# A change to a kernel

A Trainium2 kernel in raw Bass. Each change is traced through the code before it is run; then its result is given, and at the end why.

## The inputs

From the reference program:

~~~python
D_MODEL = 1024
BATCH = 1
SEQ = 512
DEPTH = 2
DEC_BATCH = 8
DEC_SEQ = 8
PAST_LEN = 4096
PAGE_SIZE = 128
D_MIX = D_MODEL
D_HALF = D_MIX // 2
LRU_HEADS = 8
LRU_HEAD_DIM = D_HALF // LRU_HEADS
LRU_CONV = 4
RG_C = 8.0
SC_CONV = 3
FFN_CONV = 3
D_FF = 2816
N_IN = 5 * D_HALF
EPS = 1e-6
kernel_name = "hybrid_rglru_shortconv_convffn_step"
_drawn_inputs = setup_inputs
def setup_inputs(seed: int = 0) -> dict:
    key = jax.random.key(seed)
    ks = iter(jax.random.split(key, 40))
    nrm = lambda shape, s: jax.random.normal(next(ks), shape, jnp.float32) * s
    d = {}
    d["x_prompt"] = nrm((BATCH, SEQ, D_MODEL), 1.0)
    d["x_sample"] = nrm((DEC_BATCH, DEC_SEQ, D_MODEL), 1.0)
    d["c_prompt"] = nrm((BATCH, D_MODEL), 1.0)
    d["c_sample"] = nrm((DEC_BATCH, D_MODEL), 1.0)
    d["state_lru_h"] = nrm((DEPTH, DEC_BATCH, D_HALF), 0.5)
    d["state_lru_conv"] = nrm((DEPTH, DEC_BATCH, LRU_CONV - 1, D_HALF), 0.5)
    d["state_sc_conv"] = nrm((DEPTH, DEC_BATCH, SC_CONV - 1, D_HALF), 0.5)
    d["state_ffn_conv"] = nrm((DEPTH, DEC_BATCH, FFN_CONV - 1, D_FF), 0.5)
    d["w_ada"] = nrm((DEPTH, D_MODEL, 6 * D_MODEL), 0.5 * D_MODEL ** -0.5)
    d["b_ada"] = nrm((DEPTH, 6 * D_MODEL), 0.01)
    d["norm1_g"] = 1.0 + nrm((DEPTH, D_MODEL), 0.01)
    d["norm2_g"] = 1.0 + nrm((DEPTH, D_MODEL), 0.01)
    d["w_in"] = nrm((DEPTH, D_MODEL, N_IN), D_MODEL ** -0.5)
    d["lru_conv_w"] = nrm((DEPTH, LRU_CONV, D_HALF), LRU_CONV ** -0.5)
    d["lru_conv_b"] = nrm((DEPTH, D_HALF), 0.01)
    d["lru_wa"] = nrm((DEPTH, LRU_HEADS, LRU_HEAD_DIM, LRU_HEAD_DIM), LRU_HEAD_DIM ** -0.5)
    d["lru_ba"] = nrm((DEPTH, D_HALF), 0.01)
    d["lru_wx"] = nrm((DEPTH, LRU_HEADS, LRU_HEAD_DIM, LRU_HEAD_DIM), LRU_HEAD_DIM ** -0.5)
    d["lru_bx"] = nrm((DEPTH, D_HALF), 0.01)
    u = jax.random.uniform(next(ks), (DEPTH, D_HALF), jnp.float32, 0.9, 0.999)
    a0 = u ** (1.0 / RG_C)
    d["lru_lambda"] = jnp.log(a0) - jnp.log1p(-a0)
    d["sc_conv_w"] = nrm((DEPTH, SC_CONV, D_HALF), SC_CONV ** -0.5)
    d["w_out"] = nrm((DEPTH, D_MIX, D_MODEL), D_MIX ** -0.5)
    d["ffn_w_up"] = nrm((DEPTH, D_MODEL, 2 * D_FF), D_MODEL ** -0.5)
    d["ffn_conv_w"] = nrm((DEPTH, FFN_CONV, D_FF), FFN_CONV ** -0.5)
    d["ffn_w_down"] = nrm((DEPTH, D_FF, D_MODEL), D_FF ** -0.5)
    d["final_g"] = 1.0 + nrm((D_MODEL,), 0.01)
    return d
def setup_inputs(seed=0):
    import zlib
    import numpy as np
    out = dict(_drawn_inputs(seed))
    spreads = {}
    factors = {'norm1_g': 3.772,
     'norm2_g': 26.719,
     'lru_ba': 43.319,
     'lru_bx': 30.467,
     'final_g': 31.062,
     'lru_conv_b': 4.554}
    for name, (base, spread) in spreads.items():
        noise = np.random.default_rng([zlib.crc32(name.encode()), seed]).standard_normal(out[name].shape)
        drawn = base * np.exp(spread * noise) if base else spread * noise
        out[name] = __import__('jax').numpy.asarray(drawn.astype(out[name].dtype))
    for name, factor in factors.items():
        out[name] = (out[name] * factor).astype(out[name].dtype)
    return out
~~~

## The kernel

This version passes the check below. Parts that the changes do not touch are left out, as marked.

~~~python
import math
from contextlib import ExitStack
import concourse.bass as bass
from concourse import mybir
F32 = mybir.dt.float32
F32R = mybir.dt.float32r
ALU = mybir.AluOpType
ACT = mybir.ActivationFunctionType
P = 128
EPS = 1e-6
RG_C = 8.0
def hybrid_trunk_kernel(nc, a, o):
    L, D = a["w_ada"].shape[:2]
    SEQ = a["x_prompt"].shape[1]
    NB, TS = a["x_sample"].shape[:2]
# ... lines 16 to 18 left out
    KX, KH, KF = D // P, DH // P, DFF // P
    HALF = (SEQ + NB * TS) // 2
# ... lines 21 to 23 left out
    ROW = 320
    PADS = 3
    SB0, SW = PADS + SEQ, PADS + TS
    PADW = SB0 + NB * SW
    NJ = 1 + NB
    GROUPS = [KF - 16, 8, 8]
    NST_ = NB * TS
    assert (L, KX, KH, KF, HALF, NJ) == (2, 8, 4, 22, 288, 9)
    V_BADA, V_N1, V_N2, V_CW, V_CB, V_BA, V_BX, V_LAM, V_SW = 0, 48, 56, 64, 80, 84, 88, 92, 96
    V_FW, V_SH, V_SLC, V_SSC, V_SF, V_SP, V_NSP, VN = 108, 174, 206, 302, 366, 718, 722, 726
    VT = [(0, 108, 4, 0), (1, 98, 4, 108), (2, 96, 4, 206), (3, 64, 4, 302),
          (4, 128, 5, 0), (5, 128, 5, 128), (6, 96, 5, 256)]
    N_LCS, N_SCS, N_HS, N_LCP, N_SCP, N_HP, N_FP, N_FS, NN = 0, 96, 160, 192, 204, 212, 216, 260, 612
    NST = [(0, 96), (96, 96), (192, 68), (260, 128), (388, 128), (516, 96)]
    NSO = [("lru_conv_s", 0, 0, 96, 0), ("sc_conv_s", 1, 0, 64, 0), ("lru_h_s", 1, 64, 32, 0),
           ("lru_conv_p", 2, 0, 12, 0), ("sc_conv_p", 2, 12, 8, 0), ("lru_h_p", 2, 20, 4, 0),
           ("ffn_conv_p", 2, 24, 44, 0), ("ffn_conv_s", 3, 0, 128, 0), ("ffn_conv_s", 4, 0, 128, 128),
           ("ffn_conv_s", 5, 0, 96, 256)]
# ... lines 42 to 49 stand in the diff
            at = place[0]
            place[0] = at + (4 * math.prod(shape[1:]) + 31) // 32 * 32
            return nc.alloc_sbuf_tensor_at(name, shape, dt, offset=at)
        def over(at, name, shape):
            return nc.alloc_sbuf_tensor_at(name, shape, F32, offset=at)
        def sem(name):
            return ctx.enter_context(nc.semaphore(name))
        X = sb("X", [P, KX, 2, HALF])
# ... lines 58 to 63 stand in the diff
        NL = wide("norm_lo")[:, :, :, 0:HALF]
# ... lines 65 to 70 stand in the diff
        WH = sb("w_hi", [P, 2, 8, 256], F32R)
        WL = sb("w_lo", [P, 2, 8, 256], F32R)
        AW = sb("ada_w", [P, 2048])
        CT = sb("silu_c", [P, KX, 32])
        VEC = sb("vec", [P, L, VN])
        GS = sb("gain", [P, KX, NJ])
        ADS = sb("ada_rows", [P, 512])
        BLK = sb("gate_w", [P, 2, KH, P])
        IDN = sb("ident", [P, P])
        AVG = sb("avg", [P, P])
# ... lines 81 to 83 left out
        ONE = over(place[0], "ones", [P, P])
        NS = sb("new_states", [P, NN])
        SMALL = sb("small", [P, 160])
        XTMP = sb("x_tmp", [P, 2, NST_])
        SEL = sb("fold", [P, NJ])
        WORK = sb("work", [P, 15 * PADW])
# ... lines 90 to 94 left out
        TR, TI, TT = wk(10), wk(11), wk(12)
# ... lines 96 to 102 left out
        SQX = [NHF[:, j * D:(j + 1) * D] for j in range(4)] + [AW[:, 0:D], AW[:, D:2 * D]]
        T1 = [wk(3)[:, 0:TOK], wk(5)[:, 0:TOK]]
        T1_HEAD = [wk(0)[:, 0:TOK], wk(1)[:, 0:TOK]]
# ... lines 106 to 111 stand in the diff
        X_ORDER = [0, 1, 4, 2, 3, 5]
        def vrow(l, i):
            return i if l else (13 if i == 0 else 6 + i)
        YROW = [RAW[:, i // 2].rearrange("p k n -> p (k n)")[:, (i % 2) * D:(i % 2 + 1) * D] for i in range(4)] \
            + [AW[:, 0:D], AW[:, D:2 * D]]
        PS = ctx.enter_context(nc.psum_tensor("ps", [P, 8, 512], F32))
        B_R, B_I, B_MISC, B_ADA = 4, 5, 6, 7
# ... lines 119 to 131 stand in the diff
            return t[:, 0:TOK].rearrange("p (h n) -> p h n", h=2)
        def pr(t3):
            return t3[:, :, 0:HP]
        def sm(t3):
            return t3[:, :, HP:HALF].rearrange("p h (b t) -> p h b t", t=TS)
        def pp(t):
            return t[:, PADS:SB0].rearrange("p (h n) -> p h n", h=2)
        def spad(t):
            return t[:, SB0:PADW].rearrange("p (b n) -> p b n", b=NB)
# ... lines 141 to 163 left out
        Y_BANK = [6, 4, 6, 0, 4, 6]
        tile_done = sem("tile_done")
        half_done, norm_p = sem("half_done"), sem("norm_p")
        half_free = [sem("half_free0"), sem("half_free1")]
        hi_half, lo_half = sem("hi_half"), sem("lo_half")
        psum_free = [sem("psum_free0"), sem("psum_free1")]
# ... lines 170 to 176 stand in the diff
        conv_out, gelu_out = sem("conv_out"), sem("gelu_out")
        lru_prod, prod_hi, mid_ready = sem("lru_prod"), sem("prod_hi"), sem("mid_ready")
        norm_f, norm_hi, norm_ready = sem("norm_f"), sem("norm_hi_ready"), sem("norm_ready")
        x_ready, sq_ready, acc_ready = sem("x_ready"), sem("sq_ready"), sem("acc_ready")
        stat_done, std_ready, diag_ready, rs_done = sem("stat_done"), sem("std_ready"), sem("diag_ready"), sem("rs_done")
        ns_ready, ns_rows, ns_out, ns_stored = sem("ns_ready"), sem("ns_rows"), sem("ns_out"), sem("ns_stored")
        dve_step, act_step, pool_step = sem("dve_step"), sem("act_step"), sem("pool_step")
        c_in, ident_ready = sem("c_in"), sem("ident_ready")
        x_in = [sem(f"x_in{i}") for i in range(6)]
        c_cols, c_sig, c_ready, v_cols, v_ready = sem("c_cols"), sem("c_sig"), sem("c_ready"), sem("v_cols"), sem("v_ready")
        x_cols, lam_e = sem("x_cols"), sem("lam_e")
        x_moved = sem("x_moved")
        fg_in, y_cols, y_rows, y_out = sem("fg_in"), sem("y_cols"), sem("y_rows"), sem("y_out")
        first_full = [sem(f"first_full{b}") for b in range(4)]
        first_used, first_rows, first_cols, first_mod = sem("first_used"), sem("first_rows"), sem("first_cols"), sem("first_mod")
        head_hi, head_lo, rs_copied, lam_ready = sem("head_hi"), sem("head_lo"), sem("rs_copied"), sem("lam_ready")
        v_first, v_in = sem("v_first"), [sem(f"v_in{l}") for l in range(L)]
# ... lines 194 to 201 stand in the diff
            return l * (TL // 2) + t // 2 + 2
# ... lines 203 to 287 left out
        def _(pool):
            pool.sem_inc(ns_stored, 1)
            nc.gpsimd.memset(IDN[:], 0.0).then_inc(pool_step, 1)
            pool.wait_ge(pool_step, 1)
            nc.gpsimd.affine_select(out=IDN[:], in_=IDN[:], compare_op=ALU.not_equal, fill=1.0, base=0,
                                    pattern=[[-1, P]], channel_multiplier=1).then_inc(ident_ready, 1)
            nc.gpsimd.memset(ONE[:], 1.0).then_inc(ident_ready, 1)
# ... lines 295 to 306 stand in the diff
                vectors(pool, l, slice(None), v_in[l])
            for l in range(L):
                pool.wait_ge(gate_done, l * 8 + 1)
                for m, w in enumerate(("lru_wa", "lru_wx")):
# ... lines 311 to 319 stand in the diff
                    dst = dst.rearrange("o b (c p) -> (o b c) p", p=P) if len(dst.shape) == 3 else \
# ... lines 321 to 325 left out
        def _(pe):
            T = nc.tensor
            pe.sem_inc(tile_done, 4)
            pe.sem_inc(ada_slices, KX + 1)
# ... lines 330 to 332 left out
            def chunk(i, s, k, hs, xh, xl, start, stop):
                r, c = i // 2, (i % 2) * P
                for h in hs:
# ... lines 336 to 338 left out
                    last = T.matmul(out, WH[:, r, k, c:c + P], xl[:, k, h, :], start=False, stop=stop)
                return last
            def tile(pair, i, xh, xl, order, ready=None, reads=1):
                if i % 2 == 0:
                    pe.wait_ge(lo_done, pair + (i // 2 + 3))
                pe.wait_ge(psum_free[i % 2], pair + (i // 2 + reads))
                if ready is None:
                    for h in range(2):
                        for j, k in enumerate(order):
                            last = chunk(i, i % 2, k, (h,), xh, xl, j == 0, j == len(order) - 1)
                else:
                    for j, k in enumerate(order):
                        pe.wait_ge(ready[0], ready[1] + (j + 1))
                        last = chunk(i, i % 2, k, (0, 1), xh, xl, j == 0, j == len(order) - 1)
                last.then_inc(tile_done, 1)
# ... lines 354 to 358 left out
            def half_tiles_of_last_four(pair, m, after):
                for h in range(2):
                    for i in range(4):
                        if h == 0 and i % 2 == 0:
                            pe.wait_ge(lo_done, pair + (i // 2 + 3))
                        if i < 2:
                            pe.wait_ge(psum_free[i], pair + 1)
                        elif h == 0:
                            pe.wait_ge(half_free[i % 2], m * 2 - 3)
                        else:
                            pe.wait_ge(psum_free[i % 2], pair + 2)
                        for k in range(KX):
                            last = half_chunk(i, i % 2, k, h, MH, ML)
                            if k == KX - 1:
                                last.then_inc(tile_done if h else half_done, 1)
                            after(h, i, k)
            def first_quad(pair, m, after, last_bank):
                for h in range(2):
                    for tiles in ((0, 1), (2, 3)):
                        for k in range(KX):
                            if tiles[0] == 0 and k % 2 == 0:
                                pe.wait_ge(norm_ready, m * 8 - 8 + h * 4 + k // 2 + 1)
                            if h == 0 and k == 0:
                                pe.wait_ge(*((lo_half, m) if tiles[0] else (lo_done, pair + 3)))
                            if h == 0 and k == KX // 2 and tiles[0]:
                                pe.wait_ge(lo_done, pair + 4)
                            for i in tiles:
                                if k == 0 and i < 2:
                                    pe.wait_ge(*((psum_free[i], pair + 1) if h else (half_free[i], m * 2 - 2)))
                                if k == 0 and i == 3 and h == 1 and last_bank is not None:
                                    pe.wait_ge(*last_bank)
                                last = half_chunk(i, i, k, h, NH, NL)
# ... lines 391 to 402 stand in the diff
                    pe.wait_ge(first_rows, b)
                for r in range(2):
                    for g in range(4):
                        last = T.matmul(PS[32 * g:32 * g + 32, B_ADA, :], CT[:, 4 * r + g, :],
                                        FIRST[b % 2][:, 4 * r + g].rearrange("p j n -> p (j n)"),
                                        start=(r == 0), stop=(r == 1))
                last.then_inc(first_used, 1)
            def first_turn(b):
# ... lines 411 to 413 left out
                for q in range(4):
                    last = T.matmul(PS[:, B_MISC, 16 * q:16 * q + NJ], ADS[:, q * P:(q + 1) * P], SEL[:], start=True, stop=True)
                last.then_inc(first_cols, 1)
            def ada_turn(m):
                pe.wait_ge(ada_rows_ready, m)
                for q in range(4):
                    last = T.transpose(PS[:, B_MISC, q * P:(q + 1) * P], ADS[:, q * P:(q + 1) * P], IDN[:])
                last.then_inc(ada_cols_done, 1)
            def norm_stats(m, h):
                pe.wait_ge(acc_ready, m * 2 + (h - 1))
                for t0, w, c in half_tiles(h):
                    last = T.matmul(stat_bank(m, h)[0:w, c:c + 1], acc_of(h)[:, t0:t0 + w], AVG[:, 0:1],
# ... lines 426 to 430 left out
            def norm_spread(m, h):
                pe.wait_ge(diag_ready, h + 1)
                for t0, w, c in half_tiles(h):
                    last = T.matmul(PS[:, B_R + h, t0:t0 + w], ONE[0:w, :], DIAG0[0:w, c, 0:w],
# ... lines 435 to 506 left out
            for i, n, b, c in VT[1:]:
                last = T.transpose(PS[:, b + 2, c:c + n], VROW[0:n, vrow(0, i), :], IDN[0:n, 0:n])
            last.then_inc(v_cols, 1)
            first_three(7)
            pe.wait_ge(v_ready, 3)
            for k in range(KX):
                for h in range(2):
                    last = half_chunk(3, 3, k, h, NH, NL)
            last.then_inc(tile_done, 1)
            def y_part(j, ks):
                i, h, t0, w = token_tiles()[Y_ORDER[j]]
                for k in ks:
                    last = T.transpose(PS[0:w, Y_BANK[j] + k // 4, (k % 4) * P:(k % 4 + 1) * P], X[:, k, h, t0:t0 + w], IDN[:])
                return last
# ... lines 521 to 551 stand in the diff
                        for i, n, b, c in VT:
                            last = T.transpose(PS[:, b, c:c + n], VROW[0:n, vrow(1, i), :], IDN[0:n, 0:n])
                        last.then_inc(v_cols, 1)
                    if t in (9, 11, 13, 15):
# ... lines 556 to 558 left out
                        pe.wait_ge(xc_ready, l * 4 + (c + 1))
# ... lines 560 to 567 stand in the diff
                                rows, out = block_of(q), block_of(q ^ m)
                                T.matmul(PS[out, B_GATE[q], :], BLK[rows, m, c, q * HD:(q + 1) * HD], XC[c][rows, PADS:SB0],
                                         start=True, stop=True)
                        for m in range(2):
                            T.matmul(PS[:, B_MISC, m * NST_:(m + 1) * NST_], BLK[:, m, c, :],
                                     spad(XC[c])[:, :, PADS:SW], start=True, stop=True).then_inc(gate_done, 1)
# ... lines 574 to 579 left out
                def norm_in_quad(m):
                    def after(h, i, k):
                        if (h, i, k) == (0, 0, KX - 2):
# ... lines 583 to 616 stand in the diff
                    half_tiles_of_last_four(l * PL + T_DN[2] // 2 + 2, l * 2 + 3, between)
                    first_quad((l + 1) * PL, l * 2 + 3, norm_in_quad(l * 2 + 3), None)
# ... lines 619 to 642 left out
        def _(act):
# ... lines 644 to 665 left out
            def ada_rows(m):
                act.wait_ge(ada_slices, m * 8 + 1)
                act.wait_ge(ada_cols_done, m - 1)
                A(ADS[:], PS[:, B_ADA, :], ACT.Copy).then_inc(ada_rows_ready, 1)
# ... lines 670 to 677 left out
            def square(e, i):
# ... lines 679 to 681 left out
                else:
                    h = (i - 4) // 4
                    A(halves(SQ[i % 2])[:, h], X[:, 4 + i % 4, h], ACT.Square).then_inc(sq_ready, 1)
            def norm_round(m, sh, j):
# ... lines 686 to 688 left out
                if j >= 2:
                    act.wait_ge(norm_ready, n - 1)
                for e in range(2):
                    k = 2 * p + e
                    ins = A(f[:, e, 0:HP], t[:, e, 0:HP], ACT.Identity, scale=GS[:, k, 0:1], bias=mod_row(sh + k)[:, 0:1])
                ins.then_inc(norm_p, 1)
# ... lines 695 to 701 stand in the diff
                root_mean(m, 0)
                square(e, 8)
                norm_round(m, sh, 0)
                split(*split0)
                square(e, 9)
                norm_round(m, sh, 1)
                norm_round(m, sh, 2)
                square(e, 10)
                norm_round(m, sh, 3)
# ... lines 711 to 717 stand in the diff
            act.wait_ge(c_cols, 1)
            A(SMALL[:, 0:72], PS[:, B_MISC, 0:72], ACT.Sigmoid).then_inc(c_sig, 1)
# ... lines 720 to 760 left out
            for l in range(L):
# ... lines 762 to 786 left out
                def gates(c):
# ... lines 788 to 792 left out
                    for m, (row, v) in enumerate(((TR, V_BA), (TI, V_BX))):
# ... lines 794 to 797 left out
                        A(spad(row)[:, :, PADS:SW], PS[:, B_MISC, m * NST_:(m + 1) * NST_].rearrange("p (b t) -> p b t", t=TS),
                          ACT.Sigmoid, bias=bias).then_inc(gate_read, 1)
                    act.wait_ge(gate_read, l * 8 + (2 * c + 2))
                    A(TT[:, PADS:], TR[:, PADS:], ACT.Tanh, scale=VEC[:, l, V_SP + c:V_SP + c + 1])
                    A(TR[:, PADS:], TR[:, PADS:], ACT.Exp, scale=VEC[:, l, V_NSP + c:V_NSP + c + 1]).then_inc(lru_act, 1)
                def root(c):
                    act.wait_ge(m2_ready, l * 4 + (c + 1))
                    A(TT[:, PADS:], TT[:, PADS:], ACT.Sqrt).then_inc(lru_act, 1)
                def sc_round(c):
                    act.wait_ge(psum_free[c % 2], read(l, T_BS + c))
                    A(MH[:, 4 + c], halves(HID[c % 2]), ACT.Copy).then_inc(prod_hi, 1)
# ... lines 809 to 822 stand in the diff
                root(2)
# ... lines 824 to 828 left out
                for c in range(KH):
                    act.wait_ge(tile_done, done(l, T_GL + c))
                    if c >= 2:
                        act.wait_ge(lru_prod, l * 4 + (c - 1))
                    A(CIN[c % 2][:, PADS:PADS + TOK].rearrange("p (h n) -> p h n", h=2), slot(c % 2),
                      ACT.Gelu_apprx_tanh).then_inc(psum_free[c % 2], 1)
# ... lines 835 to 855 stand in the diff
                        split(l, T_UP[g] // 2 + 1, q)
                    for e in range(2):
                        act.wait_ge(tile_done, l * TL + q * 4 + (T_UP[g] + e + 5))
                        A(pp(CIN[e]), pr(slot(e)), ACT.Copy)
                        A(sp4(CIN[e]), sm(slot(e)), ACT.Copy).then_inc(psum_free[e], 1)
                    split(l, T_UP[g] // 2 + 2, q)
                    for e in range(2):
                        act.wait_ge(conv_out, l * KF + q * 2 + (made + e + 1))
                        A(GE[e][:, PADS:], UC[e][:, PADS:], ACT.Gelu_apprx_tanh).then_inc(gelu_out, 1)
                    for e in range(2):
                        act.wait_ge(psum_free[e], l * PL + q * 2 + (T_UP[g] // 2 + 3))
                        A(MH[:, bass.ds(q * 2 + e, 1)].rearrange("p o h n -> p (o h) n"), halves(HID[e]), ACT.Copy)\
                            .then_inc(prod_hi, 1)
                made = 0
                for g, K in enumerate(GROUPS):
# ... lines 871 to 873 left out
                        up_quad(0, 0, 0, 2)
# ... lines 875 to 884 stand in the diff
                            square(l * 2 + 1, m)
                            if m % 2:
                                split(l, nd + 2 + m // 2)
                        act.wait_ge(ns_rows, l + 1)
                        for i, (c0, n) in enumerate(NST):
# ... lines 890 to 896 stand in the diff
            std(L * 2 + 1, 0)
# ... lines 898 to 901 left out
        def _(dve):
# ... lines 903 to 929 left out
            def modulation(m, c0, bias):
                dve.wait_ge(ada_cols_done, m)
                out = mod_rows(c0, 16).rearrange("p (g q) j -> p g q j", g=4)
                src = PS[:, B_MISC, :].rearrange("p (q g j) -> p g q j", q=4, g=4)[:, :, :, 0:NJ]
                b = bias.rearrange("p (g q u) -> p g q u", g=4, u=1).broadcast_to([P, 4, 4, NJ])
                V.tensor_tensor(out, src, b, ALU.add).then_inc(mod_ready, 1)
            def gains(l, c0, v):
                step(V.tensor_scalar(GS[:], mod_rows(c0, KX), 1.0, None, ALU.add))
                g = VEC[:, l, v:v + KX].rearrange("p (k u) -> p k u", u=1).broadcast_to([P, KX, NJ])
                step(V.tensor_tensor(GS[:], GS[:], g, ALU.mult))
# ... lines 940 to 989 left out
            def residual(wait, s, xm, mod, free, signal=None):
                dve.wait_ge(tile_done, wait)
                V.scalar_tensor_tensor(out=pr(xm), in0=pr(slot(s)), scalar=mod(0, 1), in1=pr(xm),
                                       op0=ALU.mult, op1=ALU.add)
                tmp = XTMP[:, s].rearrange("p (h b t) -> p h b t", h=2, t=TS)
                V.tensor_tensor(tmp, sm(slot(s)), perseq(mod(1, NJ)), ALU.mult).then_inc(psum_free[s], 1)
                dve.wait_ge(psum_free[s], free)
                ins = V.tensor_tensor(sm(xm), sm(xm), tmp, ALU.add)
                if signal is None:
                    step(ins)
                else:
                    ins.then_inc(signal, 1)
# ... lines 1002 to 1031 left out
            def end_and_norm(l, e, t, c, split0, split1, sh):
                m = e + 2
                end_of_first_half(l, e, t, c)
                def fill(p):
                    if p == 0:
                        half_residual(l, e, t, c, 9)
                    if p == 1:
                        split(*split0)
                    if p == 2:
                        sum_square(e, 8)
                        sum_square(e, 9)
                        half_residual(l, e, t, c, 10)
                    if p == 3:
                        half_residual(l, e, t, c, 11)
                        sum_square(e, 10)
                normalise(m, sh, 0, fill)
                sum_square(e, 11)
                split_half(m, *split1, 0)
                split_half(m, *split1, 1)
                inverse_root(m, 1)
                normalise(m, sh, 1, lambda p: None)
# ... lines 1053 to 1132 left out
            def softplus():
# ... lines 1134 to 1146 left out
                for l in range(L):
                    sp, nsp = VEC[:, l, V_SP:V_SP + 4], VEC[:, l, V_NSP:V_NSP + 4]
                    m0, q0 = M0[:, 4 * l:4 * l + 4], Q[:, 4 * l:4 * l + 4]
                    step(V.tensor_scalar(m0, VEC[:, l, V_LAM:V_LAM + 4], -1.0, 0.0, ALU.mult, ALU.max))
                    step(V.scalar_tensor_tensor(out=m0, in0=q0, scalar=2.0, in1=m0, op0=ALU.mult, op1=ALU.add))
                    V.tensor_scalar(sp, m0, RG_C, None, ALU.mult).then_inc(lam_ready, 1)
                    V.tensor_scalar(nsp, m0, -RG_C, None, ALU.mult).then_inc(lam_ready, 1)
            for l in range(L):
                split(l, 2)
                slc = VEC[:, l, V_SLC:V_SLC + 96].rearrange("p (b k c) -> p b k c", k=3, c=KH)
                nlcs = NS[:, N_LCS:N_LCS + 96].rearrange("p (b k c) -> p b k c", k=3, c=KH)
                nlcp = NS[:, N_LCP:N_LCP + 12].rearrange("p (k c) -> p k c", c=KH)
                for c in range(KH):
                    row, s = CIN[c % 2], c % 2
                    step(V.tensor_copy(spad(row)[:, :, 0:3], slc[:, :, :, c]))
                    dve.wait_ge(psum_free[s], read(l, c))
# ... lines 1163 to 1232 left out
                sc_product(0)
# ... lines 1234 to 1241 stand in the diff
                sc_conv(2)
# ... lines 1243 to 1250 stand in the diff
                sc_product(3)
# ... lines 1252 to 1255 left out
                for c in range(KH):
                    s = c % 2
                    dve.wait_ge(psum_free[s], read(l, T_GL + c))
# ... lines 1259 to 1263 left out
                    low(ML[:, c], halves(HID[s]), MH[:, c], mid_ready)
                split(l, 11)
                for m in range(4):
# ... lines 1267 to 1275 stand in the diff
                        split(l, 12 + m // 2)
                end_and_norm(l, l * 2, T_WOUT, MOD_G1, (l, T_UP[0] // 2), (l, T_UP[0] // 2 + 1), MOD_SH2)
                ssf = VEC[:, l, V_SF:V_SF + 352].rearrange("p (b k m) -> p b k m", k=2, m=KF)
                nfs = NS[:, N_FS:N_FS + 352].rearrange("p (b k m) -> p b k m", k=2, m=KF)
                nfp = NS[:, N_FP:N_FP + 44].rearrange("p (k m) -> p k m", m=KF)
                def up_quad(g, q, made, v_slot):
                    if v_slot == 0:
                        split(l, T_UP[g] // 2 + 1, q)
                    for e in range(2):
# ... lines 1285 to 1287 left out
                        dve.wait_ge(psum_free[e], l * PL + q * 2 + (T_UP[g] // 2 + 2))
# ... lines 1289 to 1302 left out
                made = 0
                for g, K in enumerate(GROUPS):
                    base, at, first = step.base, step.n, 0
                    if g == 0:
                        up_quad(0, 0, 0, 2)
                        first = 1
                        assert step.n == at + UP_STEPS
                    with dve.Fori(first, K // 2) as q:
                        step.base, step.n = base + at + q * UP_STEPS, 0
# ... lines 1312 to 1319 stand in the diff
                        with dve.Fori(0, 2) as q:
                            step.base, step.n = base + at + q * 4, 0
                            for e in range(4):
                                if e % 2 == 0:
# ... lines 1324 to 1349 stand in the diff
                dve.wait_ge(y_cols, j + 1)
                V.scalar_tensor_tensor(out=YROW[i][0:w].rearrange("p (b n) -> p b n", b=2),
                                       in0=PS[0:w, Y_BANK[j]:Y_BANK[j] + 2, :],
# ... lines 1353 to 1359 stand in the diff
            half_residual(*end, 9)
# ... lines 1361 to 1378 left out
def kernel(**inputs):
# ... lines 1380 to 1387 left out
    L, DB, _, DH = inputs["state_lru_conv"].shape
# ... lines 1389 to 1397 left out
~~~

## The check

Each version is built for the chip and then run in the instruction-level simulator with its race detector on. The run must end, and the outputs must be finite and agree with the reference within bounds. A version can fail by a data race, a semaphore race, a deadlock, NaN or inf, wrong values, a read of memory that it has not written, or a refusal by the build. The simulator fills memory that was never written with NaN and refuses most reads of bytes that still belong to an earlier tile. The race detector takes semaphore waits and drains, with what follows from them, as order. Queue order serves between TensorE's matmuls and transposes, except in the row-tile case below; on another engine it does not order a compute instruction's write after an earlier compute instruction's read, whatever the distance. It also counts as data races, when nothing orders them, two engines on one PSUM bank and 32-partition quadrant, reads included; two matmuls from different row tiles of one tiling mode into one bank and quadrant; and two Pool instructions in which different Q7 cores both read or both write the same 16 partitions, the cores being counted from each operand's start partition. A wait on an engine's compute instruction covers its earlier compute instructions. Most reads of SBUF or PSUM bytes last written under another tensor's name are refused, padding included.

## Change 1, to the kernel above

~~~diff
--- before.py
+++ after.py
@@ -42,8 +42,8 @@
     T_CS, T_HS, T_BS, T_GL, T_WOUT = 4, 8, 12, 16, 20
     T_UP, T_DN = [28, 48, 72], [40, 64, 88]
     TL, PL = 96, 48
-    MOD_SH1, MOD_G1, MOD_SH2, MOD_SC2, MOD_G2 = 0, 16, 24, 32, 40
-    MOD_SC1 = 8
+    MOD_SH1, MOD_SC1, MOD_G1, MOD_SH2 = 0, 8, 16, 24
+    MOD_SC2, MOD_G2 = (32, 48), (40, 56)
     with ExitStack() as ctx:
         place = [16512]
         def sb(name, shape, dt=F32):
@@ -58,6 +58,7 @@
         assert place[0] % 256 == 128
         def wide(name):
             return sb(name, [P, KX, 2, ROW], F32R)
+        MODN = over(place[0], "mod_next", [P, 2 * KX, ROW])
         NHB = wide("norm_hi")
         NH = NHB[:, :, :, 0:HALF]
         MODS = over(place[0], "mod", [P, 2 * KX, ROW])
@@ -65,6 +66,7 @@
         at_mid = place[0]
         MH = wide("mid_hi")[:, :, :, 0:HALF]
         ML = wide("mid_lo")[:, :, :, 0:HALF]
+        AW_MID = [over(at_mid + i * 8 * KX * ROW, f"ada_w_mid{i}", [P, 2048]) for i in range(2)]
         FIRST = [over(at_mid + b * 8 * KX * 256, f"ada_first{b}", [P, KX, 2, 256]) for b in range(2)]
         RAW = sb("w_raw", [P, 2, 8, 256])
         assert place[0] % 256 == 128
@@ -106,6 +108,8 @@
         DIAG0 = WORK[:, 13 * PADW:13 * PADW + 6 * P].rearrange("p (i n) -> p i n", i=6)
         RS = [wk(4)[:, 0:HALF], wk(10)[:, 0:HALF]]
         NSR = WORK[:, 7 * PADW:7 * PADW + 6 * P].rearrange("p (i n) -> p i n", i=6)
+        AW_WORK = [WORK[:, 6 * PADW + i * 2048:6 * PADW + (i + 1) * 2048] for i in range(2)]
+        assert 6 * PADW + 2 * 2048 <= 13 * PADW
         FGB = WORK[:, 0:D]
         XROW = WORK[:, 0:6 * D].rearrange("p (a n) -> p a n", a=6)
         VROW = WORK[:, 6 * D:6 * D + 15 * P].rearrange("p (a n) -> p a n", a=15)
@@ -119,13 +123,14 @@
         B_GATE = [B_R, B_I]
         def mod_rows(c, n):
             s, r = divmod(c, 2 * KX)
-            return MODS[:, r:r + n, HALF + NJ * s:HALF + NJ * (s + 1)]
+            t, at = (MODS, HALF + NJ * s) if s < 3 else (MODN, HALF)
+            return t[:, r:r + n, at:at + NJ]
         def mod_row(c, q=None):
             s, r = divmod(c, 2 * KX)
-            at = HALF + NJ * s
+            t, at = (MODS, HALF + NJ * s) if s < 3 else (MODN, HALF)
             if q is None:
-                return MODS[:, r, at:at + NJ]
-            return MODS[:, bass.ds(q + r, 1), at:at + NJ].rearrange("p o j -> p (o j)")
+                return t[:, r, at:at + NJ]
+            return t[:, bass.ds(q + r, 1), at:at + NJ].rearrange("p o j -> p (o j)")
         def block_of(q):
             return slice(q * HD, (q + 1) * HD)
         def halves(t):
@@ -170,7 +175,7 @@
         raw_full = [sem("raw_full0"), sem("raw_full1")]
         raw_rows = [sem("raw_rows0"), sem("raw_rows1")]
         hi_done, lo_done = sem("hi_done"), sem("lo_done")
-        ada_w_full, ada_slices = sem("ada_w_full"), sem("ada_slices")
+        ada_w_full, ada_slices = [sem(f"ada_w_full{b}") for b in range(3)], sem("ada_slices")
         ada_rows_ready, ada_cols_done, mod_ready = sem("ada_rows_ready"), sem("ada_cols_done"), sem("mod_ready")
         blk_full, gate_done, gate_read, xc_ready = sem("blk_full"), sem("gate_done"), sem("gate_read"), sem("xc_ready")
         lru_act, m2_ready, scan_ready = sem("lru_act"), sem("m2_ready"), sem("scan_ready")
@@ -194,8 +199,18 @@
         t1_ready, ns_read = sem("t1_ready"), sem("ns_read")
         NVEC, NFIRST = 16, 9
         block = ctx.enter_context(nc.Block())
-        def ada_rounds(l):
-            return ((l, 1), (l, 2), (l + 1, 0))[:3 if l < L - 1 else 2]
+        ADA_ROUNDS = ((0, 1), (0, 2), (1, 0), (1, 1), (1, 2))
+        EARLY = {6: (0, 1, 2), 8: (3, 4, 5), 10: (6, 7), 12: (8, 9, 10), 14: (11, 12, 13), 16: (14, 15)}
+        NEARLY = 2 * KX
+        def thirds(s):
+            return (range(s, s + 3), range(s + 3, s + 6), range(s + 6, s + 8))
+        AFTER_UP = {(0, 1, 3): thirds(NEARLY)[0], (0, 2, 3): thirds(NEARLY)[1]}
+        AFTER_DOWN = {(0, 0, 3): thirds(NEARLY)[2]}
+        for g_ in (1, 2):
+            for q_ in range(3):
+                AFTER_UP[g_, q_, 3] = thirds(NEARLY + g_ * KX)[q_]
+        def ada_buffer(s):
+            return (AW[:], *(t[:] for t in (AW_MID if s < NEARLY else AW_WORK)))[s % 3]
         def done(l, t):
             return l * TL + t + 5
         def read(l, t):
@@ -295,12 +310,16 @@
             nc.gpsimd.memset(AVG[:], 1.0 / D).then_inc(ident_ready, 1)
             nc.gpsimd.memset(EPST[:], EPS).then_inc(ident_ready, 1)
             nc.gpsimd.memset(BLK[:], 0.0).then_inc(pool_step, 1)
-            def ada_load(n, l, r, k):
-                chunk = l * KX + k
-                pool.wait_ge(ada_slices, n + 1)
-                pool.dma_start(AW[:], a["w_ada"].rearrange("l (k p) c -> (l k) p c", p=P)
-                               [bass.ds(chunk, 1), :, r * 2048:(r + 1) * 2048]
-                               .rearrange("o p c -> p (o c)")).then_inc(ada_w_full, 16)
+            def ada_load(s):
+                (lr, r), k = ADA_ROUNDS[s // KX], s % KX
+                if s in (1, 2):
+                    pool.wait_ge(first_used, s + 2)
+                if s == NEARLY:
+                    pool.wait_ge(norm_ready, 2 * KX)
+                if s >= 3:
+                    pool.wait_ge(ada_slices, KX + 1 + (s - 2))
+                pool.dma_start(ada_buffer(s), a["w_ada"][lr, k * P:(k + 1) * P, r * 2048:(r + 1) * 2048])\
+                    .then_inc(ada_w_full[s % 3], 16)
             pool.wait_ge(pool_step, 2)
             pool.wait_ge(first_full[3], 32)
             for l in range(1, L):
@@ -311,9 +330,9 @@
                     for q in range(2):
                         src = a[w][l:l + 1].rearrange("o (c q) i j -> q i (o c) j", q=2)[q]
                         pool.dma_start(BLK[q * HD:(q + 1) * HD, m, :, q * HD:(q + 1) * HD], src).then_inc(blk_full, 16)
-                for i, (lr, r) in enumerate(ada_rounds(l)):
-                    with pool.Fori(0, KX) as k:
-                        ada_load(l * 24 + k + (8 + 8 * i), lr, r, k)
+                if l == 0:
+                    for s in range(len(ADA_ROUNDS) * KX):
+                        ada_load(s)
                 pool.wait_ge(ns_read, l * 6 + 6)
                 for name, i, r, n, r0 in NSO:
                     dst = o["new_" + name][l:l + 1]
@@ -391,12 +410,16 @@
                                 if k == KX - 1 and h == 1:
                                     last.then_inc(tile_done, 1)
                             after(h, tiles[0], k)
-            def ada_slice(n, k):
-                pe.wait_ge(ada_w_full, (n - KX) * 16 + 16)
-                for g in range(4):
-                    last = T.matmul(PS[32 * g:32 * g + 32, B_ADA, :], CT[:, k, :], AW[:, g * 512:(g + 1) * 512],
-                                    start=(k == 0), stop=(k == KX - 1))
-                last.then_inc(ada_slices, 1)
+            def ada_group(slices):
+                for s in slices:
+                    k, w = s % KX, ada_buffer(s)
+                    if k == 0:
+                        pe.wait_ge(ada_rows_ready, s // KX + 1)
+                    pe.wait_ge(ada_w_full[s % 3], s // 3 * 16 + 16)
+                    for g in range(4):
+                        last = T.matmul(PS[32 * g:32 * g + 32, B_ADA, :], CT[:, k, :], w[:, g * 512:(g + 1) * 512],
+                                        start=(k == 0), stop=(k == KX - 1))
+                    last.then_inc(ada_slices, 1)
             def first_product(b):
                 pe.wait_ge(first_full[b], 32)
                 if b:
@@ -521,31 +544,21 @@
             def y_tile(j):
                 y_part(j, range(KX)).then_inc(y_cols, 1)
             for l in range(L):
-                rounds = len(ada_rounds(l))
-                late = 0 if l < L - 1 else 1
-                def slice_after(t):
-                    if late and t == 6:
-                        return
-                    n = t - 4 - (late if t > 6 else 0)
-                    i, k = n // 8, n % 8
-                    if t == 4:
-                        pe.wait_ge(psum_free[1], l * PL + 3)
-                    if i < rounds:
-                        if k == 0:
-                            pe.wait_ge(ada_rows_ready, l * 3 + (i + 1))
-                        ada_slice(l * 24 + (8 + 8 * i + k), k)
                 for t in range(4, T_WOUT + 4):
                     if t < T_WOUT:
                         tile(l * PL + t // 4 * 2, t % 4, NH, NL, range(KX), reads=0 if t < 6 else 1)
                     else:
                         tile(l * PL + t // 4 * 2, t % 4, MH, ML, [4, 5, 6, 7, 0, 1, 2, 3],
                              (mid_ready, l * 30) if t == T_WOUT else None)
-                    if t == 12 + 2 * late:
-                        pe.wait_ge(gate_read, l * 8 + 4 + 2 * late)
-                        ada_turn(l * 3 + 2)
-                    if t == 20 + late:
-                        ada_turn(l * 3 + 3)
-                    slice_after(t)
+                    if l == 0 and t == 12:
+                        pe.wait_ge(gate_read, 4)
+                        ada_turn(2)
+                    if l == 0 and t == 20:
+                        ada_turn(3)
+                    if l == 0 and t in EARLY:
+                        if t == 6:
+                            pe.wait_ge(psum_free[1], 3)
+                        ada_group(EARLY[t])
                     if l == 0 and t == 5:
                         pe.wait_ge(v_in[1], 16 * NVEC)
                         pe.wait_ge(psum_free[0], 3)
@@ -560,8 +573,8 @@
                         if c == 0:
                             pe.wait_ge(blk_full, l * 64 + 64)
                         else:
-                            if c == 2 + late:
-                                pe.wait_ge(mod_ready, l * 3 + 2)
+                            if l == 0 and c == 2:
+                                pe.wait_ge(mod_ready, 2)
                             pe.wait_ge(gate_read, l * 8 + 2 * c)
                         for m in range(2):
                             for q in range(2):
@@ -583,34 +596,44 @@
                             norm_mean(m, 1)
                     return after
                 between = norm_in_jobs(l * 2 + 2, (gate_read, l * 8 + 8))
-                def after_w_out(h, i, k):
-                    between(h, i, k)
-                    if i % 2 == 1 and k == KX - 1:
-                        slice_after(T_WOUT + 4 + 2 * h + i // 2)
-                half_tiles_of_last_four(l * PL + T_WOUT // 2 + 2, l * 2 + 2, after_w_out)
+                half_tiles_of_last_four(l * PL + T_WOUT // 2 + 2, l * 2 + 2, between)
                 pe.wait_ge(mod_ready, l * 3 + 3)
-                first_quad(l * PL + T_UP[0] // 2, l * 2 + 2, norm_in_quad(l * 2 + 2), (ada_rows_ready, l * 3 + rounds + 1))
-                for i in range(4):
-                    tile(l * PL + 2 + T_UP[0] // 2, i, NH, NL, range(KX), reads=0 if i < 2 else 1)
+                first_quad(l * PL + T_UP[0] // 2, l * 2 + 2, norm_in_quad(l * 2 + 2), (ada_rows_ready, l * 3 + 3))
+                def up_tiles(g, q, reads=1):
+                    for i in range(4):
+                        tile(l * PL + q * 2 + T_UP[g] // 2, i, NH, NL, range(KX), reads=reads if i < 2 else 1)
+                        if l == 0 and (g, q, i) in AFTER_UP:
+                            ada_group(AFTER_UP[g, q, i])
+                def down_tiles(g, q, made):
+                    for i in range(4):
+                        tile(l * PL + q * 2 + T_DN[g] // 2, i, MH, ML, range(GROUPS[g]),
+                             (mid_ready, l * 30 + made) if i == 0 else None)
+                        if l == 0 and (g, q, i) in AFTER_DOWN:
+                            ada_group(AFTER_DOWN[g, q, i])
+                        if l == 0 and (g, q, i) in ((0, 1, 1), (1, 0, 1), (2, 0, 0)):
+                            pe.wait_ge(mod_ready, g + 3)
+                            ada_turn(g + 4)
+                        if g == 2 and i == 1:
+                            pe.wait_ge(ns_ready, l + 1)
+                            pe.wait_ge(mod_ready, 6)
+                            for j, (c0, n) in enumerate(NST):
+                                last = T.transpose(PS[0:n, B_MISC if j < 4 else B_R, (j % 4) * P:(j % 4 + 1) * P],
+                                                   NS[:, c0:c0 + n], IDN[:])
+                            last.then_inc(ns_rows, 1)
                 made = 8
                 for g, K in enumerate(GROUPS):
-                    with pe.Fori(2 if g == 0 else 0, K // 2) as q:
-                        for i in range(4):
-                            tile(l * PL + q * 2 + T_UP[g] // 2, i, NH, NL, range(KX))
-                    if g == 0 and l < L - 1:
-                        ada_turn(l * 3 + 4)
-                    with pe.Fori(0, 2 if g < 2 else 1) as q:
-                        for i in range(4):
-                            tile(l * PL + q * 2 + T_DN[g] // 2, i, MH, ML, range(K),
-                                 (mid_ready, l * 30 + made) if i == 0 else None)
-                            if g == 2 and i == 1:
-                                pe.wait_ge(ns_ready, l + 1)
-                                if l < L - 1:
-                                    pe.wait_ge(mod_ready, l * 3 + 4)
-                                for j, (c0, n) in enumerate(NST):
-                                    last = T.transpose(PS[0:n, B_MISC if j < 4 else B_R, (j % 4) * P:(j % 4 + 1) * P],
-                                                       NS[:, c0:c0 + n], IDN[:])
-                                last.then_inc(ns_rows, 1)
+                    if g == 0:
+                        up_tiles(0, 1, 0)
+                    if l == 0:
+                        for q in range(2 if g == 0 else 0, K // 2):
+                            up_tiles(g, q)
+                        for q in range(2 if g < 2 else 1):
+                            down_tiles(g, q, made)
+                    else:
+                        with pe.Fori(2 if g == 0 else 0, K // 2) as q:
+                            up_tiles(g, q)
+                        with pe.Fori(0, 2 if g < 2 else 1) as q:
+                            down_tiles(g, q, made)
                     made += K
                 between = norm_in_jobs(l * 2 + 3, (ns_read, l * 6 + 6))
                 if l < L - 1:
@@ -695,7 +718,7 @@
                 act.wait_ge(norm_p, n + 1)
                 act.wait_ge(norm_f, n + 1)
                 A(k_pair(NH, p, h), f, ACT.Copy).then_inc(norm_hi, 1)
-            def end_and_norm(l, e, split0, split1, sh, between):
+            def end_and_norm(l, e, split0, split1, sh):
                 m = e + 2
                 for i in range(4, 8):
                     square(e, i)
@@ -711,7 +734,6 @@
                 square(e, 11)
                 split_halves(*split1, part=0)
                 split_halves(*split1, part=1)
-                between()
                 root_mean(m, 1)
                 for p in range(4):
                     norm_round(m, sh, 4 + p)
@@ -809,14 +831,12 @@
                 gates(0)
                 root(0)
                 split(l, 6)
-                if l < L - 1:
-                    ada_rows(l * 3 + 2)
+                if l == 0:
+                    ada_rows(2)
                 split(l, 7)
                 gates(1)
                 sc_round(0)
                 root(1)
-                if l == L - 1:
-                    ada_rows(l * 3 + 2)
                 split(l, 8)
                 gates(2)
                 sc_round(1)
@@ -835,21 +855,18 @@
                     if c == 1:
                         split(l, 10)
                     act.wait_ge(lru_prod, l * 4 + (c + 1))
+                    if l == 0 and c == 0:
+                        act.wait_ge(ada_slices, KX + 1 + NEARLY)
                     A(MH[:, c], halves(HID[c % 2]), ACT.Copy).then_inc(prod_hi, 1)
-                if l < L - 1:
-                    ada_rows(l * 3 + 3)
+                if l == 0:
+                    ada_rows(3)
                 split(l, 11)
-                if l == L - 1:
-                    ada_rows(l * 3 + 3)
                 act.preload_act_table(ACT.Sqrt)
                 for m in range(4):
                     square(l * 2, m)
                     if m % 2:
                         split(l, 12 + m // 2)
-                def end_of_sqrt():
-                    if l < L - 1:
-                        ada_rows(l * 3 + 4)
-                end_and_norm(l, l * 2, (l, T_UP[0] // 2), (l, T_UP[0] // 2 + 1), MOD_SH2, end_of_sqrt)
+                end_and_norm(l, l * 2, (l, T_UP[0] // 2), (l, T_UP[0] // 2 + 1), MOD_SH2)
                 act.preload_act_table(ACT.Gelu_apprx_tanh)
                 def up_quad(g, q, made, v_slot):
                     if v_slot == 0:
@@ -875,10 +892,14 @@
                     with act.Fori(1 if g == 0 else 0, K // 2) as q:
                         up_quad(g, q, made, 0)
                     nd = T_DN[g] // 2
+                    if l == 0 and g:
+                        ada_rows(g + 4)
                     split(l, nd + 1)
                     if g < 2:
                         for n in range(nd + 2, nd + 5):
                             split(l, n)
+                            if l == 0 and g == 0 and n == nd + 3:
+                                ada_rows(4)
                     else:
                         act.preload_act_table(ACT.Sqrt)
                         for m in range(4):
@@ -890,7 +911,7 @@
                             A(NSR[0:n, i, :], PS[0:n, B_MISC if i < 4 else B_R, (i % 4) * P:(i % 4 + 1) * P],
                               ACT.Copy).then_inc(ns_read, 1)
                         if l < L - 1:
-                            end_and_norm(l, l * 2 + 1, (l, PL), (l + 1, 1), MOD_SH1, lambda: None)
+                            end_and_norm(l, l * 2 + 1, (l, PL), (l + 1, 1), MOD_SH1)
                     made += K
             for i in range(4, 8):
                 square(L * 2 - 1, i)
@@ -1234,8 +1255,8 @@
                 lru_m2(1)
                 sc_low(0)
                 lru_scan(1)
-                if l < L - 1:
-                    modulation(l * 3 + 2, 16, VEC[:, l, 16:32])
+                if l == 0:
+                    modulation(2, 16, VEC[:, 0, 16:32])
                 sc_conv(1)
                 sc_product(1)
                 split(l, 8)
@@ -1243,8 +1264,6 @@
                 lru_m2(2)
                 sc_low(1)
                 sc_product(2)
-                if l == L - 1:
-                    modulation(l * 3 + 2, 16, VEC[:, l, 16:32])
                 lru_scan(2)
                 sc_low(2)
                 sc_conv(3)
@@ -1267,9 +1286,10 @@
                     residual(done(l, T_WOUT + m), m % 2, X[:, m], lambda a_, b_, m=m: mod_row(MOD_G1 + m)[:, a_:b_],
                              read(l, T_WOUT + m), x_ready)
                     if m == (0 if l < L - 1 else 2):
-                        modulation(l * 3 + 3, 32, VEC[:, l, 32:48])
+                        if l == 0:
+                            modulation(3, MOD_SC2[0], VEC[:, 0, 32:48])
                         dve.wait_ge(mod_ready, l * 3 + 3)
-                        gains(l, MOD_SC2, V_N2)
+                        gains(l, MOD_SC2[l], V_N2)
                     if m:
                         sum_square(l * 2, m - 1)
                     if m % 2:
@@ -1312,8 +1332,6 @@
                         up_quad(g, q, made, 0)
                         assert step.n == UP_STEPS, step.n
                     step.base, step.n = base, at + UP_STEPS * (K // 2)
-                    if g == 0 and l < L - 1:
-                        modulation(l * 3 + 4, MOD_SH1, VEC[:, l + 1, 0:16])
                     nd = T_DN[g] // 2
                     if g < 2:
                         base, at = step.base, step.n
@@ -1324,26 +1342,29 @@
                                     split(l, nd + 1 + e // 2, q)
                                 residual(l * TL + q * 4 + (T_DN[g] + e + 5), e % 2,
                                          X[:, bass.ds(q * 4 + e, 1)].rearrange("p o h n -> p (o h) n"),
-                                         lambda a_, b_, e=e: mod_row(MOD_G2 + e, q * 4)[:, a_:b_],
+                                         lambda a_, b_, e=e: mod_row(MOD_G2[l] + e, q * 4)[:, a_:b_],
                                          l * PL + q * 2 + (T_DN[g] // 2 + e // 2 + 2))
                             assert step.n == 4
                         step.base, step.n = base, at + 8
+                        if l == 0:
+                            modulation(g + 4, (MOD_SH1, MOD_G1)[g], VEC[:, 1, 16 * g:16 * g + 16])
                     else:
                         V.tensor_copy(XTMP[:, 0, 0:1], NS[:, 0:1]).then_inc(ns_ready, 1)
                         dve.wait_ge(ns_ready, l + 1)
                         split(l, nd + 1)
                         if l < L - 1:
-                            dve.wait_ge(mod_ready, l * 3 + 4)
+                            dve.wait_ge(mod_ready, 4)
                             gains(l + 1, MOD_SC1, V_N1)
+                            modulation(6, MOD_SC2[1], VEC[:, 1, 32:48])
                         for m in range(4):
-                            residual(done(l, T_DN[g] + m), m % 2, X[:, m], lambda a_, b_, m=m: mod_row(MOD_G2 + m)[:, a_:b_],
+                            residual(done(l, T_DN[g] + m), m % 2, X[:, m], lambda a_, b_, m=m: mod_row(MOD_G2[l] + m)[:, a_:b_],
                                      read(l, T_DN[g] + m), x_ready)
                             if m:
                                 sum_square(l * 2 + 1, m - 1)
                             if m % 2:
                                 split(l, nd + 2 + m // 2)
                         if l < L - 1:
-                            end_and_norm(l, l * 2 + 1, T_DN[g], MOD_G2, (l, PL), (l + 1, 1), MOD_SH1)
+                            end_and_norm(l, l * 2 + 1, T_DN[g], MOD_G2[l], (l, PL), (l + 1, 1), MOD_SH1)
                     made += K
             def y_row(j):
                 i, h, t0, w = token_tiles()[Y_ORDER[j]]
@@ -1353,7 +1374,7 @@
                                        scalar=RST[0:w, 3 * h + t0 // P:3 * h + t0 // P + 1],
                                        in1=FGB[0:w].rearrange("p (b n) -> p b n", b=2),
                                        op0=ALU.mult, op1=ALU.mult).then_inc(y_rows, 1)
-            end = (L - 1, L * 2 - 1, T_DN[2], MOD_G2)
+            end = (L - 1, L * 2 - 1, T_DN[2], MOD_G2[L - 1])
             end_of_first_half(*end)
             dve.wait_ge(fg_in, 16)
             sum_square(L * 2 - 1, 8)
~~~

### Trace

1. The diff, hunk by hunk.
- Constants: `MOD_SC2 = (32, 48)` and `MOD_G2 = (40, 56)` become per layer.
- `MODN` lies over norm_hi, and `AW_MID` over mid_hi and mid_lo.
- `AW_WORK` is cut from `WORK`.
- `mod_rows` and `mod_row` gain a fourth set.
- `ada_w_full` becomes three semaphores. A table of 40 slices replaces `ada_rounds`.
- Pool: `ada_load(s)` is unrolled and runs at l == 0 only.
- PE: `ada_group` replaces `ada_slice`. Turns 2 and 3 stay, and turns 4, 5, 6 move into the down tiles. `first_quad`'s last wait becomes `l * 3 + 3`.
- ACT: `ada_rows(4..6)` move, and a wait on `ada_slices` guards `MH[:, 0]`.
- DVE: modulations 4 to 6 move, and gains and G2 take per-layer offsets.

2. Modulation space. Set s starts at column 288 + 9s, so sets 0, 1, 2 end at 315, inside ROW 320. c = 48 gives s = 3, r = 0, and `MODN[:, 0:16, 288:297]`. c = 56 gives r = 8, and `bass.ds(q + r, 1)` reaches at most row 15. `MODN` has 16 rows of 320, the same bytes as norm_hi, and `NH` uses only columns 0:288. Does a norm_hi write own those bytes? `SQX` goes through `NHF` for the input rows, before `modulation(6)` writes under the name `MODN`. Layer 1 reads come later under that same name.

3. Live values. `modulation(4)` replaces SH1/SC1, whose layer 0 use ended in the head. `modulation(5)` at g == 1 replaces G1/SH2 of layer 0, last read in norm 2, and all eight `norm_ready` counts of that norm precede the FFN. G2 of layer 0 in columns 306:315 survives, since round (1, 2) goes to `MODN`. Biases 0:16, 16:32 and 32:48 of layer 1 match rounds 0, 1, 2.

4. Mid buffers. `AW_MID[0]` is bytes 0..8191 of the mid area, `AW_MID[1]` is 20480..28671. `FIRST[0]` is 0..16383 and `FIRST[1]` 16384..32767. s = 1 waits `first_used` 3, so products 0 and 2 have read FIRST[0]. s = 2 waits 4, which covers product 3. An MH row pair is 2560 bytes. `sc_round` writes `MH[:, 4 + c]` from byte 10240 on, clear of 8191, and the low half is likewise clear. Rows 0..3 are written in the GL loop after `act.wait_ge(ada_slices, KX + 1 + NEARLY)`, that is 25 = 9 + 16. DVE's `low(ML[:, c], ...)` reads `MH[:, c]`, so it follows that ACT write. Every MH/ML element that matmuls read is rewritten under its own name.

5. Load counts. s = 3 waits `ada_slices` 10, slice 0. s = 16 waits 23, slice 13, the previous user of index 1. s = 39 waits 46, slice 36. PE waits `s // 3 * 16 + 16` on semaphore s % 3: 16 for s = 0, 96 for s = 16, 224 for s = 39. One semaphore never has two loads in flight, because load s + 3 waits for slice s and PE has already seen load s land. That meets the Trainium skill's DMA warning about sharing one semaphore between in-flight transfers. s = 0 has no wait now; the old one was for 9, met by `pe.sem_inc(ada_slices, KX + 1)` alone, so no data order is lost.

6. Work buffers. Columns 3618..7713 end before 13 * 603 = 7839. s = 16 waits `norm_ready` 16, the whole of norm 2, so TR/TI/TT and `RS[1]` of layer 0 are finished. `NSR` (columns 4221..4988) and the next `RS[1]` are written after `ada_rows(6)`, which needs 49 = 9 + 40. On DVE, `modulation(6)` waits for turn 6 before the norm. Do CIN, UC, GE or HID lie in wk(6)..wk(12)? Those lines are left out; no printed line shows an overlap.

7. B_ADA, bank 7. Does a first-quad output still sit there when slice 16 writes? `first_quad` uses slot 3, and its wait on `ada_rows_ready` suggests that this covers bank 7. Tile (0,1,3) has pair 16 and waits `psum_free[1]` 18. Tile 31's read gives 17 and tile 33's gives 18, so reaching 18 needs the slot 3 read too. Group 16..18 is issued after that tile. In the early phase, t == 6 waits `psum_free[1]` 3, the read of tile 3. Group starts 0, 8, 16, 24, 32 wait `ada_rows_ready` 1, 2, 3, 4, 5, and from 2 on each is the previous round's copy. `first_quad` waits 3, then 6, again the last copies. The quad that opens layer 1 has no last-bank wait, but turn 6 already waited for the sixth copy.

8. B_MISC, bank 6. Turn 2 follows gate_read 4, and the c == 2 gates wait `mod_ready` 2. Turns 4, 5, 6 wait `mod_ready` 3, 4, 5. The new-state transposes wait 6. Layer 1 has no turns, so its removed waits leave nothing to guard; slot 3 of its first quad is released by t = 7, which waits `psum_free[1]` 52, before the gates at t = 9.

9. Cycles, early. ACT's `ada_rows(2)` needs `ada_slices` 17, reached at t = 10. `gates(1)` follows it, and PE needs gate_read 4 only at t = 12. Slices 14 and 15 at t = 16 wait only for DMA, so ACT's wait for 25 is met before W_OUT. `ada_rows(3)` precedes turn 3 at t = 20.

10. Cycles, late. `ada_rows(4)` needs 33, reached after down tile (0,0,3), and sits after ACT's split 23, which needs those same tiles. Turn 4 follows tile (0,1,1), whose pair 22 was split earlier. `ada_rows(5)` needs 41, reached at (1,2,3), before split 33; pair 32 came from the last up quad. `ada_rows(6)` needs 49, and turn 6 follows tile (2,0,0) of pair 44, also already split. DVE's `modulation(6)` then meets the transposes' wait without needing later PE work. Pool's 40 loads end before it waits ns_read 6.

11. ADS and DVE order. Each `ada_rows(m)` waits `ada_cols_done` m - 1 before overwriting ADS. Layer 1 residuals read G1 from `modulation(5)` after tile_done counts that PE raised after waiting `mod_ready` 6, which orders the same-engine read. Gains of layer 1 wait 4, then 6.

12. Legality and tables. Slices 16..23, 24..31 and 32..39 are each placed once, at q = 1, 2 with down q = 0 for g = 0, and at q = 0, 1, 2 otherwise. Layer 1 keeps `Fori` and never evaluates the table lookup, because `l == 0` is tested first. DMA sources and buffers are both 128 x 2048.

13. Weighing. The riskiest access is the DMA into `AW_WORK` during the FFN. Its start is closed by `pool.wait_ge(norm_ready, 2 * KX)` and its end by `ada_rows(6)`; the FFN row indices are unseen. The next is bank 7 at slice 16, closed by the count 18. No printed line gives a fault, so the forecast is that the check passes.

Verdict before the run: it passes the check (chance of passing: 80 in 100).

### Result

The version was refused by the build.

~~~text
AssertionError: Valid range for Sqrt on the Scalar Engine is [0.0, 3.32306998946229e35], got -0.0034347584
~~~

## Trying a fix

The message names a value that the Sqrt meets, -0.0034347584, not an order. `root(c)` takes `Sqrt` over `TT[:, PADS:]`, which includes the three padding columns before each sample sequence. `gates` writes `TR` in those only through `spad(row)[:, :, PADS:SW]`, yet applies `Tanh` to all of `TR[:, PADS:]`, so old padding enters. `AW_WORK[1]` is columns 5666..7713 of `WORK`; the padding of `TR`, from 10 * 603 + 515 = 6545, lies inside. Change 1 thus leaves signed `w_ada` values there for layer 1, and a negative one likely gives the negative square. The left-out scan likely kept this padding harmless before. The repair must supply zeros after slice 39 is read and before layer 1's `gates(0)`. After `modulation(6)` both hold. `TT` padding is rewritten by `Tanh`; `TI` padding reaches no printed Sqrt.

~~~diff
--- before.py
+++ after.py
@@ -1357,4 +1357,5 @@
                             gains(l + 1, MOD_SC1, V_N1)
                             modulation(6, MOD_SC2[1], VEC[:, 1, 32:48])
+                            step(V.memset(spad(TR)[:, :, 0:PADS], 0.0))
                         for m in range(4):
                             residual(done(l, T_DN[g] + m), m % 2, X[:, m], lambda a_, b_, m=m: mod_row(MOD_G2[l] + m)[:, a_:b_],
~~~

`modulation(6)` waits for turn 6, which follows all 40 slices, so the memset meets no load or matmul read. ACT reaches layer 1's gates through later DVE counts, which cover it. `RS[1]` uses columns 0:288 of the row and `NSR` ends at 4988, so neither touches the padding. The extra `step` lies outside any `Fori` assertion. The remaining risk is another row between wk(6) and wk(11) whose padding must also survive in left-out lines. Chance of passing: 76 in 100.

The patched version passed the check.

The run confirms that zeros in the `TR` padding after `modulation(6)` cure the fault; the patched version was not run on a chip. No part of the change or its overlaps is given up. "`gates` writes `TR` in those only through" is false: `PADS:SW` leaves those columns out. The bound of slice 39 is later than needed: slice 39 goes to `AW`, and the last slice in `AW_WORK[1]` is 38. That the scan kept them harmless, and how the negative square arises, remain guesses at left-out lines. No printed line shows another place to mend.

## Why change 1 failed

What decides the case is that an operation over a whole row also reads the columns that no write since the loan has set. Here the loan is `AW_WORK[1]`, filled by slices 17, 20, up to 38 during layer 0's FFN, and the full-width readers of the `TR` gaps are the Tanh and Exp of layer 1's `gates`. The Tanh scale `V_SP` is `m0` times `RG_C`. The printed start of `m0` is clamped at zero, and the term `q0` added in `softplus` is computed in left-out lines; taking it as non-negative, as a softplus needs, a negative gap gives a tanh that is not positive.

Before the change no printed write reached these gaps between the layers: `RS[1]` takes only columns 0 to 287 of `wk(10)`. What the gaps held then is not printed. With the gaps at zero, as the patch leaves them, the tanh is zero, and the Exp over the same columns gives one, which is not negative either.

The build refuses this version, so no program exists and nothing reaches a chip.

The trace in hindsight. The forecast was wrong. Step 6 saw the right buffer and closed it with "TR/TI/TT and `RS[1]` of layer 0 are finished". That settles the last layer 0 access, but assumes that layer 1 rewrites every column it reads. The printed `gates` shows otherwise: its sample write starts at `PADS` within each sequence, while the two calls after it start at `PADS` of the row and run to its end. With PADS 3, TS 8 and SW 11, three columns per sequence are read and not rewritten there. Setting the first of them against the range of `AW_WORK[1]` would have shown weights in them.

Step 6 also asked about CIN, UC, GE and HID, yet never asked what must survive inside the three rows that it named. Step 13 ranked this access as the riskiest, but weighed the start and end of the loan and the unseen FFN rows, not the contents left behind. Its "No printed line gives a fault" passed over the full-width calls in the printed `gates`. The semaphore counts of steps 5, 7 and 9 hold on recount, and the patched version passes with them unchanged.

To carry over. When a change lends a work buffer to new data between two uses, compare the columns that the later use writes with those it reads. Padding gaps set earlier and read by full-width operations are lost unless they are set again.
